# A change to a kernel

A Trainium2 kernel in raw Bass. Each change is traced through the code before it is run; then its result is given, and at the end why.

## The inputs

From the reference program:

~~~python
D_MODEL = 1024
BATCH = 1
SEQ = 2048
DEPTH = 1
D_G = D_MODEL // 4
N_GROUPS = 5
D_MIX = N_GROUPS * D_G
N_SUB = 4
HEAD_DIM = D_G // N_SUB
CONV_A = 3
CONV_D = 31
CHUNK = 128
POOL_WINDOWS = (2, 4, 8, 16)
MEM_LEN = 256
LN_EPS = 1e-5
DEEPNORM_ALPHA = (2.0 * DEPTH) ** 0.25
DEEPNORM_BETA = (8.0 * DEPTH) ** -0.25
SPLIT_SIZES = (D_G, D_G, D_G, D_G, D_G, D_G, D_G, D_G, D_G, D_MIX)
D_IN = sum(SPLIT_SIZES)
SPLIT_OFFSETS = tuple(int(o) for o in np.cumsum(SPLIT_SIZES)[:-1])
N_META = 16
GRID_W = 64
Q_BLOCK = 128
ROPE_THETA = 10000.0
MLA_HEADS = 4
Q_LORA = 256
KV_LORA = 128
NOPE_DIM = 128
ROPE_DIM = 64
V_DIM = 128
QK_DIM = NOPE_DIM + ROPE_DIM
GQA_HEADS = 4
GQA_KV_HEADS = 2
GQA_DIM = 128
AXIAL_HALF = GQA_DIM // 2
MLA_WIDTH = MLA_HEADS * V_DIM
GQA_WIDTH = GQA_HEADS * GQA_DIM
MIX_WIDTH = MLA_WIDTH + GQA_WIDTH
IN_SPLITS = (Q_LORA, KV_LORA, ROPE_DIM, GQA_HEADS * GQA_DIM, GQA_KV_HEADS * GQA_DIM, GQA_KV_HEADS * GQA_DIM)
IN_COLS = sum(IN_SPLITS)
def setup_inputs(seed=0):
    out = dict(first_inputs(seed))
    for name, value in second_inputs(seed + 1).items():
        if name != "x":
            out[name + "_2"] = value
    return out
def setup_inputs(seed=0):
    import zlib
    import numpy as np
    out = dict(_drawn_inputs(seed))
    spreads = {}
    factors = {'sg_ln_g': 5.808,
     'sg_ln_b': 6.113,
     'sg_b': 3.312,
     'pool_scale': 2.736,
     'cc_dw_b': 3.941,
     'cc_ln_g': 3.944,
     'cc_ln_b': 3.445,
     'g_q_gqa_2': 3.469,
     'g_k_gqa_2': 3.15,
     'b_router_2': 3.089,
     'b_gate_up_2': 8.0,
     'b_down_2': 6.446,
     'ln2_b_2': 2.85}
    for name, (base, spread) in spreads.items():
        noise = np.random.default_rng([zlib.crc32(name.encode()), seed]).standard_normal(out[name].shape)
        drawn = base * np.exp(spread * noise) if base else spread * noise
        out[name] = __import__('jax').numpy.asarray(drawn.astype(out[name].dtype))
    for name, factor in factors.items():
        out[name] = (out[name] * factor).astype(out[name].dtype)
    return out
~~~

## The kernel

This version passes the check below. Parts that the changes do not touch are left out, as marked.

~~~python
import itertools
from contextlib import ExitStack, nullcontext
import numpy as np
import concourse.bass as bass
from concourse import mybir
ALU = mybir.AluOpType
ACT = mybir.ActivationFunctionType
AX = mybir.AxisListType.X
F32 = mybir.dt.float32
F32R = mybir.dt.float32r
I32 = mybir.dt.int32
U32 = mybir.dt.uint32
S = 2048
D = 1024
# ... lines 15 to 19 left out
GT = 52
# ... lines 21 to 25 left out
SQK_M = 192 ** -0.5
SQK_G = 128 ** -0.5
PC_CONVA, PC_DW, PC_DWB, PC_CLG, PC_CLB, PC_PS, PC_GQA, PC_GKV = 0, 6, 68, 70, 72, 74, 76, 78
# ... lines 29 to 37 left out
        at, held = {}, {}
# ... lines 39 to 44 left out
class Steps:
    def __init__(self, nc, name, names, since=None):
        self.sem = since.sem if since else nc.alloc_semaphore(name)
        self.n = since.last if since else 0
# ... lines 49 to 51 left out
    def step(self, *name):
        self.n += 1
        assert self.value[name] == self.n, (name, self.value[name], self.n)
        return self.sem, 1
    def at(self, *name):
        return self.sem, self.value[name]
class Loads:
    def __init__(self, nc, name, since=None):
        self.sem = since.sem if since else nc.alloc_semaphore(name)
        self.n = self.base = since.n if since else 0
# ... lines 62 to 64 left out
    def at(self, n):
        return self.sem, self.base + 16 * n
class Gate:
    def __init__(self, nc):
        self.over = {e: nc.alloc_semaphore(f"over_{e}") for e in ("pe", "dve", "act", "pool", "sp")}
        self.junk = nc.alloc_sbuf_tensor("junk", [128, 16], F32)
# ... lines 71 to 74 left out
def meet(nc, G):
# ... lines 76 to 79 left out
    nc.tensor.sem_inc(G.over["pe"], 1)
    nc.sync.sem_inc(G.over["sp"], 1)
# ... lines 82 to 89 left out
def mixer_stage(nc, A, banks, yTd, ident, eps_ln, ctx):
    M = Stage()
    M.A, M.yTd, M.ident, M.eps = A, yTd, ident, eps_ln
    def sb(name, shape, dt=F32):
        return ctx.enter_context(nc.sbuf_tensor("m_" + name, shape, dt))
# ... lines 95 to 136 left out
    M.ps, M.full = banks.ap, banks.full
# ... lines 138 to 177 left out
    M.bank = banks.turns(proj, (0, 1, 2)) | banks.turns(misc, (3, 4, 5, 6, 7))
    M.v, M.a, M.g = Steps(nc, "steps_vector", v), Steps(nc, "steps_scalar", a), Steps(nc, "steps_pool", g)
    M.const, M.kv = Loads(nc, "m_const"), Loads(nc, "m_kv")
# ... lines 181 to 187 left out
    at = M.place[M.groups[n]]
# ... lines 189 to 205 left out
    sp, A = nc.sync, M.A
# ... lines 207 to 239 left out
    pe, ps, full, bank, v, a, g = nc.tensor, M.ps, M.full, M.bank, M.v, M.a, M.g
    def opened(key):
        b, _, before = bank[key]
# ... lines 243 to 369 left out
def mixer_act(nc, M):
    act, ps, v, a, A = nc.scalar, M.ps, M.v, M.a, M.A
# ... lines 372 to 402 left out
    def weigh(c, m):
# ... lines 404 to 406 left out
        for h in range(4):
            p = ps[M.bank[("s", c, m, h % 2)][0]]
            t = act.activation(M.pe_[:, h, :], p[:, (h // 2) * 256:(h // 2 + 1) * 256], ACT.Exp,
                               bias=nb[:, h:h + 1], scale=0.125, accum_out=sm[:, h:h + 1])
# ... lines 411 to 435 left out
    for c in range(4):
# ... lines 437 to 488 left out
        act.activation(M.tmp[:, 0, :], p[:, :], ACT.Sqrt, bias=M.eps[:], scale=1.0).then_inc(*a.step("var", c))
        for j in range(2):
            p = product("pool", c, j)
            act.activation(M.yT[:, 4 + j, :], p[:, :], ACT.Copy, scale=M.pc[:, PC_PS + j:PC_PS + j + 1]).then_inc(*a.step("pool", c, j))
# ... lines 493 to 497 left out
        for j in range(2):
            act.activation(M.acc[:, j, :], M.acc[:, j, :], ACT.Silu, bias=M.pc[:, PC_CLB + j:PC_CLB + j + 1],
                           scale=M.pc[:, PC_CLG + j:PC_CLG + j + 1]).then_inc(*a.step("silu", c, j))
        split(c, 9)
        act.wait_ge(*v.at("gag", c, 3))
        act.activation(M.st[:, 48:52], M.st[:, 41:48:2], ACT.Sqrt, bias=M.eps[:], scale=1.0).then_inc(*a.step("gsd", c))
# ... lines 504 to 522 left out
    dve, ps, v, a, g = nc.vector, M.ps, M.v, M.a, M.g
# ... lines 524 to 707 left out
def join_stage(nc, A, banks, yTd, h0d, w2r, eps_ln, since, ctx):
    J = Stage()
    J.A, J.yTd, J.h0d, J.w2r, J.eps = A, yTd, h0d, w2r, eps_ln
    def sb(name, shape, dt=F32):
        return ctx.enter_context(nc.sbuf_tensor("j_" + name, shape, dt))
# ... lines 713 to 718 left out
    J.LN = sb("LN", [128, 4, 1024])
# ... lines 720 to 722 left out
    J.ps, J.full = banks.ap, banks.full
# ... lines 724 to 726 left out
    g = [("mul", -1, 1), ("add", -1, 1)]
    for i in range(17):
# ... lines 729 to 738 left out
        g += [("mul", i, 0)] if now else []
        g += [("mul", i - 1, 1), ("add", i - 1, 1)] if back else []
    J.bank = banks.turns([("out", i, n) for i in range(16) for n in range(2)], tuple(range(8)))
    J.v, J.a, J.g = Steps(nc, "", v, since.v), Steps(nc, "", a, since.a), Steps(nc, "", g, since.g)
# ... lines 743 to 750 left out
    sp, A = nc.sync, J.A
# ... lines 752 to 785 left out
    pe, ps, v = nc.tensor, J.ps, J.v
    def opened(i, n):
        b, _, before = J.bank[("out", i, n)]
# ... lines 789 to 815 left out
def join_act(nc, J):
    act, a, v = nc.scalar, J.a, J.v
    for i, n in enumerate(("ln_emb_g_2", "ln_emb_b_2", "ln_g", "ln_b")):
        act.dma_start(J.LN[:, (2, 3, 0, 1)[i], :], bcast(J.A[n], 1024)).then_inc(*J.lnld.more())
# ... lines 820 to 827 left out
    def deviation(i, q):
        z = J.st[0:NM if i < 0 else 128, i % 2, q]
        act.wait_ge(*v.at("ag", i, q))
        act.activation(z[:, 14:15], z[:, 13:14], ACT.Sqrt, bias=J.eps[0:NM if i < 0 else 128, :], scale=1.0).then_inc(*a.step("sd", i, q))
# ... lines 832 to 844 left out
def join_dve(nc, J):
# ... lines 846 to 875 left out
    for i in range(17):
# ... lines 877 to 885 left out
        if i >= 1:
            y = J.x[:, (i - 1) % 3]
            dve.wait_ge(*g.at("mul", i - 1, 0))
            dve.tensor_tensor(y, y, J.LN[:, 1, :], ALU.add).then_inc(*v.step("first", i - 1, 1))
# ... lines 890 to 897 left out
def join_pool(nc, J):
    pool, g, v = nc.gpsimd, J.g, J.v
    pool.wait_ge(J.lnld.sem, J.lnld.n)
    def scale(i, q, x):
        n = NM if i < 0 else 128
        pool.wait_ge(*v.at("ts", i, q))
        pool.tensor_tensor(x, x, J.LN[0:n, 2 * q, :], ALU.mult).then_inc(*g.step("mul", i, q))
        if q:
            pool.wait_ge(*g.at("mul", i, q))
            pool.tensor_tensor(x, x, J.LN[0:n, 3, :], ALU.add).then_inc(*g.step("add", i, q))
    scale(-1, 1, J.h0[0:NM, 1])
    for i in range(17):
        if i < 16:
            scale(i, 0, J.x[:, i % 3])
        if i >= 1:
            scale(i - 1, 1, J.h0[:, (i - 1) % 2])
# ... lines 914 to 917 left out
def project_stage(nc, A, banks, h0d, qTd, kTd, vd, w2r, early, ident, eps_rms, since, ctx):
    P = Stage()
    P.A, P.h0d, P.qTd, P.kTd, P.vd, P.ident, P.eps = A, h0d, qTd, kTd, vd, ident, eps_rms
    def sb(name, shape, dt=F32):
        return ctx.enter_context(nc.sbuf_tensor("p_" + name, shape, dt))
# ... lines 923 to 943 left out
    P.ps, P.full = banks.ap, banks.full
# ... lines 945 to 962 left out
    P.bank = banks.turns(z, (0, 1, 2, 3, 4)) | banks.turns(b, (5, 6, 7))
    P.a, P.v, P.g = Steps(nc, "", a, since.a), Steps(nc, "", v, since.v), Steps(nc, "", g, since.g)
    P.const = Loads(nc, "p_const")
# ... lines 966 to 974 left out
    sp, A = nc.sync, P.A
# ... lines 976 to 1015 left out
    pe, ps, v, a, g, ident = nc.tensor, P.ps, P.v, P.a, P.g, P.ident
    def opened(*key):
        b, _, before = P.bank[key]
# ... lines 1019 to 1110 left out
def project_act(nc, P):
    act, ps, a, v, st = nc.scalar, P.ps, P.a, P.v, P.st
# ... lines 1113 to 1129 left out
    for n, _, r, whole in P.tiles:
        before = None
# ... lines 1132 to 1147 left out
        if whole:
            act.activation(st[0:r, 8:9], st[0:r, 0:1], ACT.Sqrt, bias=P.eps[0:r, :], scale=1.0 / 256).then_inc(*a.step("sd1", n))
        act.activation(st[0:r, 9:16], st[0:r, 1:8], ACT.Sqrt, bias=P.eps[0:r, :], scale=1.0 / 128).then_inc(*a.step("sd", n))
# ... lines 1151 to 1154 left out
        if whole:
            act.activation(P.an[0:r, 0:256], p[0:r, 0:256], ACT.Copy, scale=st[0:r, 16:17]).then_inc(*a.step("aq", n))
        act.activation(P.an[0:r, 256:384], p[0:r, 256:384], ACT.Copy, scale=st[0:r, 17:18]).then_inc(*a.step("ak", n))
# ... lines 1158 to 1160 left out
        for k in range(0 if whole else 2, 3):
            t = act.activation(P.aT[:, k, 0:r], p[:, k * 128:k * 128 + r], ACT.Copy, scale=P.pc[:, k:k + 1])
# ... lines 1163 to 1185 left out
    dve, ps, a, v, g, st = nc.vector, P.ps, P.a, P.v, P.g, P.st
# ... lines 1187 to 1265 left out
    pool, g, v, A = nc.gpsimd, P.g, P.v, P.A
# ... lines 1267 to 1300 left out
class Early:
    def __init__(self, nc):
        with ExitStack() as life:
            def sb(name, shape, dt=F32):
                return life.enter_context(nc.sbuf_tensor("a_" + name, shape, dt))
# ... lines 1306 to 1313 left out
        with ExitStack() as life:
            raw = life.enter_context(nc.sbuf_tensor("r_raw", [128, 2, 8, 512], F32, side="right"))
            life.enter_context(nc.sbuf_tensor("a_front", [128, 26608 // 4], F32))
# ... lines 1317 to 1322 left out
    def rotated(self, nc, ctx):
        self.KR = ctx.enter_context(nc.sbuf_tensor("a_KR", [128, 2, L], F32R, side="right"))
# ... lines 1325 to 1329 left out
        for to, h in ((self.K0, 0), (self.KR, 4)):
            sp.dma_start(to[:, :, 15 * 128:S].bitcast(F32), kTd[:, h, :, 15 * 128:S].rearrange("z p n -> p z n")).then_inc(*on.more())
def attend_stage(nc, A, banks, qTd, kTd, vd, od, ident, early, ctx):
    P = Stage()
    P.A = A
    P.early = early
    P.qTd, P.kTd, P.vd, P.od, P.ident = qTd, kTd, vd, od, ident
    def sb(name, shape, dt=F32):
        return ctx.enter_context(nc.sbuf_tensor("a_" + name, shape, dt))
# ... lines 1339 to 1342 left out
    P.QR = ctx.enter_context(nc.sbuf_tensor("a_QR", [128, 2, S], F32R, side="right"))
# ... lines 1344 to 1346 left out
    P.ps, P.full = banks.ap, banks.full
# ... lines 1348 to 1372 left out
    P.bank = banks.turns(s, (0, 1, 2, 3, 4)) | banks.turns(t, (5, 6)) | banks.turns(o, (7,))
# ... lines 1374 to 1396 left out
    sp, qTd, kTd, vd = nc.sync, P.qTd, P.kTd, P.vd
# ... lines 1398 to 1455 left out
    pe, ps, v, a, ident = nc.tensor, P.ps, P.v, P.a, P.ident
    def opened(*key):
        b, _, before = P.bank[key]
# ... lines 1459 to 1523 left out
def attend_act(nc, P):
    act, ps, v, a = nc.scalar, P.ps, P.v, P.a
    for m in range(P.N + 6):
# ... lines 1527 to 1532 left out
        for what, n, c in by_turns(m):
# ... lines 1534 to 1542 left out
            if what == "s" and n < P.N:
# ... lines 1544 to 1550 left out
                act.activation(P.P[:, n % 2, lo:lo + w], p[:, 0:w], ACT.Exp, bias=P.sc[:, n % 2, 6:7],
                               scale=SQK_M if P.steps[n][0] < 4 else SQK_G,
                               accum_out=P.sc[:, n % 2, 8 + c:9 + c]).then_inc(*a.step("s", n, c))
def attend_dve(nc, P):
    dve, ps, v, a = nc.vector, P.ps, P.v, P.a
# ... lines 1556 to 1604 left out
def route_stage(nc, A, banks, h0d, od, h1d, sumd, tabd, R, W, ident, eps_ln, eps_rms, since, ctx):
    P = Stage()
    P.A, P.h0d, P.od, P.h1d, P.sumd, P.tabd, P.R, P.ident, P.eps_ln, P.eps_rms = A, h0d, od, h1d, sumd, tabd, R, ident, eps_ln, eps_rms
    def sb(name, shape, dt=F32):
        return ctx.enter_context(nc.sbuf_tensor("o_" + name, shape, dt))
# ... lines 1610 to 1616 left out
    P.LN = sb("LN", [128, 2, 1024])
    P.br = sb("br", [128, 32])
    P.erow = sb("erow", [128, 32])
    P.before = sb("before", [128, 128])
# ... lines 1621 to 1643 left out
    P.C = sb("C", [128, 32])
# ... lines 1645 to 1649 left out
    P.ps, P.full = banks.ap, banks.full
# ... lines 1651 to 1659 left out
    for i in range(18):
# ... lines 1661 to 1677 left out
        g += [("mul", i), ("add", i)] if now else []
    b += [("cnt",), ("tab",)]
    v += [("end", k) for k in range(34)]
    P.bank = banks.turns(b, tuple(range(8)))
    P.a, P.v, P.g = Steps(nc, "", a, since.a), Steps(nc, "", v, since.v), Steps(nc, "", g, since.g)
    P.const, P.tab0, P.scat = (Loads(nc, "o_" + n) for n in ("const", "zt", "scatter"))
# ... lines 1684 to 1687 left out
def route_sync(nc, P):
    sp, A, v = nc.sync, P.A, P.v
# ... lines 1690 to 1699 left out
    for d in (P.h1d, P.sumd):
        sp.dma_start(d[S:S + 128, :], P.zrow[:]).then_inc(*P.tab0.more())
    for i in range(16):
# ... lines 1703 to 1709 left out
        for d in (P.h1d, P.sumd):
# ... lines 1711 to 1714 left out
    pe, ps, v, a, g, ident = nc.tensor, P.ps, P.v, P.a, P.g, P.ident
    def opened(*key):
        b, _, before = P.bank[key]
# ... lines 1718 to 1776 left out
def route_act(nc, P):
    act, ps, v, a = nc.scalar, P.ps, P.v, P.a
# ... lines 1779 to 1781 left out
    def norms(i):
# ... lines 1783 to 1791 left out
        act.activation(z[:, 2:4], z[:, 0:2], ACT.Sqrt, bias=P.eps_rms[:], scale=1.0 / 512).then_inc(*a.step("sd", i))
# ... lines 1793 to 1805 left out
    for i in range(18):
# ... lines 1807 to 1814 left out
        if i < 16:
            act.wait_ge(*v.at("ag", i))
            act.activation(P.sl_[:, 14:15], P.sl_[:, 13:14], ACT.Sqrt, bias=P.eps_ln[:], scale=1.0).then_inc(*a.step("lsd", i))
        if i + 2 < 16:
            norms(i + 2)
        if 1 <= i < 17:
            ex = P.ex[:, (i - 1) % 2]
            act.wait_ge(*v.at("neg", i - 1))
            act.activation(ex[:, 0:4], ex[:, 0:4], ACT.Exp, bias=ex[:, 4:5], scale=1.0, accum_out=ex[:, 5:6]).then_inc(*a.step("exp", i - 1))
def route_dve(nc, P):
    dve, ps, v, a, g, R = nc.vector, P.ps, P.v, P.a, P.g, P.R
# ... lines 1826 to 1843 left out
            dve.tensor_tensor(P.oTl[:, i % 2, ks, :].rearrange("p a b -> p (a b)"), ps[P.bank[("to", i, hf)][0]][:, :],
                              P.oTh[:, i % 2, ks, :].rearrange("p a b -> p (a b)").bitcast(F32), ALU.subtract).then_inc(*v.step("to", i, hf))
# ... lines 1846 to 1851 left out
    def norm(i):
# ... lines 1853 to 1865 left out
        link(dve.tensor_copy(P.C[:], p[:, 0:32]), "C", i)
# ... lines 1867 to 1907 left out
    for i in range(18):
# ... lines 1909 to 1912 left out
        if i < 16:
            residual(i, 1)
            norm(i)
# ... lines 1916 to 1959 left out
def route_pool(nc, P):
    pool, A, v, g, R = nc.gpsimd, P.A, P.v, P.g, P.R
    pool.dma_start(P.LN[:, 0, :], bcast(A["ln1_g_2"], 1024)).then_inc(*P.const.more())
    pool.dma_start(P.LN[:, 1, :], bcast(A["ln1_b_2"], 1024)).then_inc(*P.const.more())
# ... lines 1964 to 1971 left out
    for i in range(18):
        if i < 16:
            x = P.h1[:, i % 3]
            pool.wait_ge(*v.at("ts", i))
            pool.tensor_tensor(x, x, P.LN[:, 0, :], ALU.mult).then_inc(*g.step("mul", i))
            pool.wait_ge(*g.at("mul", i))
            pool.tensor_tensor(x, x, P.LN[:, 1, :], ALU.add).then_inc(*g.step("add", i))
# ... lines 1979 to 1993 left out
def experts_stage(nc, A, banks, h1d, sumd, tabd, R, ident, ctx):
    E = Stage()
    E.A, E.h1d, E.sumd, E.tabd, E.R, E.ident = A, h1d, sumd, tabd, R, ident
    def sb(name, shape, dt=F32):
        return ctx.enter_context(nc.sbuf_tensor("e_" + name, shape, dt))
# ... lines 1999 to 2002 left out
    E.G, E.T = banks.ap[0:5], banks.ap[5:8]
    E.raw = R.raw[:].rearrange("p c k n -> p c (k n)")
    E.wh = sb("wh", [128, 2, 2048], F32R)
    E.wl = sb("wl", [128, 2, 2048], F32R)
    E.bg = sb("bg", [16, 128])
    E.bgT = sb("bgT", [128, 16])
    E.one = sb("one", [128, 16])
    E.bd = sb("bd", [128, 1024])
    E.own = sb("own", [128, 4, 2], I32)
    sb("even", [128, 88])
    E.idx, E.hx = R.idx, R.hx
    E.hT = sb("hT", [128, 2, 8, 512], F32R)
    E.aTh = sb("aTh", [128, 8, 512], F32R)
    E.aTl = sb("aTl", [128, 8, 512], F32R)
    E.gate = sb("gate", [128, 512])
    E.up = sb("up", [128, 2, 512])
    E.Y = sb("Y", [128, 4, 1024])
    E.junk = sb("junk", [128, 8])
    E.raw_full, E.raw_in, E.raw_free = R.raw_full, sem("raw_in"), sem("raw_free")
    E.hi_full = sem("hi_full")
    E.w_full, E.w_free = sem("w_full"), sem("w_free")
    E.bg_full, E.bg_free = sem("bg_full"), sem("bg_free")
    E.bd_full, E.bd_free = sem("bd_full"), sem("bd_free")
    E.idx_full, E.rows_in = R.idx_full, R.rows_in
    E.hx_full, E.hx_free = sems("hx_full", 4), sems("hx_free", 4)
    E.t_full, E.t_hi, E.t_free = sems("t_full", 3), sems("t_hi", 3), sems("t_free", 3)
    E.hT_full = sems("hT_full", 4)
    E.aT_full, E.bias_full = sem("aT_full"), sem("bias_full")
    E.g_full, E.g_free = sems("g_full", 5), sems("g_free", 5)
    E.bias_in, E.l_in = sem("bias_in"), sem("l_in")
    E.glu, E.sig, E.a_full, E.a_hi = sem("glu"), sem("sig"), sem("a_full"), sem("a_hi")
    E.out_full, E.y_full, E.out_free = sems("out_full", 4), sems("y_full", 4), sems("out_free", 4)
    E.own_in, E.own_full, E.summed = sem("own_in"), sem("own_full"), sem("summed")
    E.dv, E.warmed = sem("dv"), sem("warmed")
    return E
def take(eng, s, n=1):
    eng.wait_ge(s, n)
    eng.sem_inc(s, -n)
def product_bank(c, b):
    return b if b or c % 2 == 0 else 4
def rows_bank(b, hf):
    return (2 * b + hf) % 3
WIDTHS = (192, 224, 256, 352, 432, 512)
TAKEN = (192, 256, 432, 512)
BOTH = 256
def by_width(eng, m, program, widths):
    if len(widths) == 1:
        program(widths[0])
        return
    n = len(widths) // 2
    with eng.If(m <= widths[n - 1]):
        by_width(eng, m, program, widths[:n])
    with eng.If(m > widths[n - 1]):
        by_width(eng, m, program, widths[n:])
def present(eng, r, b):
    return eng.If(r > b) if b else nullcontext()
SWIGLU_ALPHA = 1.702
def groups(E, eng):
    return eng.Fori(0, eng.value_load(E.R.ngr, min_val=1, max_val=GT - 1))
def entry(E, eng, row, q, lo, hi):
    return eng.value_load(E.R.tab[row:row + 1, bass.ds(q, 1)], min_val=lo, max_val=hi)
class Ahead:
    def __init__(self, E, eng, name):
        self.E, self.eng = E, eng
        self.now, self.next, self.last, self.rows = (eng.alloc_register(f"e_{name}_{n}") for n in ("now", "next", "last", "rows"))
        for reg, row, q in ((self.now, 1, 0), (self.next, 1, 1), (self.rows, 4, 0)):
            eng.reg_mov(reg, entry(E, eng, row, q, 0, 512 if row == 4 else 4))
    def group(self):
        snap = self.eng.snap
        return snap(self.now, min_val=1, max_val=4), snap(self.next, min_val=0, max_val=4), snap(self.rows, min_val=0, max_val=512)
    def look(self, q):
        self.eng.reg_mov(self.rows, entry(self.E, self.eng, 4, q + 1, 0, 512))
        self.eng.reg_mov(self.last, entry(self.E, self.eng, 1, q + 2, 0, 4))
    def move(self):
        self.eng.reg_mov(self.now, self.eng.snap(self.next, min_val=0, max_val=4))
        self.eng.reg_mov(self.next, self.eng.snap(self.last, min_val=0, max_val=4))
def experts_sync(nc, E):
    sp, A = nc.sync, E.A
    def landed(c):
        take(sp, E.raw_full[c % 2], 16)
        sp.sem_inc(E.raw_in, 1)
    def weights(c, src):
        take(sp, E.raw_free)
        sp.dma_start(E.raw[:, c % 2], src).then_inc(E.raw_full[c % 2], 16)
        landed(c)
    def bias(e):
        sp.dma_start(E.bg[:], A["bgu"][bass.ds(e, 1), :].rearrange("o (t p) -> (o t) p", p=128)).then_inc(E.bg_full, 16)
    bias(entry(E, sp, 0, 0, 0, NE - 1))
    landed(0)
    landed(1)
    with groups(E, sp) as q:
        e = entry(E, sp, 0, q, 0, NE - 1)
        en = entry(E, sp, 0, q + 1, 0, NE - 1)
        for c in range(6):
            if c == 0:
                take(sp, E.bg_free)
                bias(en)
            if c == 2:
                take(sp, E.bd_free)
                sp.dma_start(E.bd[:], A["bdn"][bass.ds(e, 1), :].broadcast_to([128, 1024])).then_inc(E.bd_full, 16)
            d = (c + 2) % 6
            src = A["wgu"][bass.ds(e if c < 2 else en, 1), d] if d < 4 else A["wdn"][bass.ds(e, 1), d - 4]
            weights(d, src.rearrange("o p n -> p (o n)"))
def experts_pool(nc, E):
    pool = nc.gpsimd
    def places(row):
        return E.tabd[bass.ds(row, 512), :].rearrange("(j p) o -> p j o", p=128)
    def gather(r, b):
        with pool.If(r > b):
            take(pool, E.hx_free[b])
            pool.indirect_dma_start(out=E.hx[:, b, :], out_offset=None, in_=E.h1d,
                                    in_offset=bass.IndirectOffsetOnAxis(ap=E.idx[:, b, 0:1], axis=0)).then_inc(E.rows_in[b], 16)
            pool.reg_mov(fetched[b], pool.snap(fetched[b], min_val=0, max_val=16 * GT) + 16)
    def gathered(r, b):
# ... lines 2117 to 2127 stand in the diff
    kept = {n: pool.alloc_register("e_" + n) for n in names}
    fetched = [pool.alloc_register(f"e_fetched{b}") for b in range(4)]
    for x in (kept["r2"], kept["blk2"]):
        pool.reg_mov(x, 0)
    for x in fetched:
        pool.reg_mov(x, 16)
    for b in range(4):
        pool.wait_ge(E.rows_in[b], 16)
    first = entry(E, pool, 1, 0, 1, 4)
    for n, value in (("r1", first), ("row1", entry(E, pool, 2, 0, 0, NE * CAP - 512)), ("blk1", entry(E, pool, 3, 0, 0, 4 * GT))):
        pool.reg_mov(kept[n], value)
    for b in range(4):
        with present(pool, first, b):
            take(pool, E.hx_free[b])
            pool.sem_inc(E.hx_full[b], 1)
    with pool.Fori(0, pool.value_load(E.R.ngr, min_val=1, max_val=GT - 4) + 1) as q:
        r = entry(E, pool, 1, q + 1, 0, 4)
        row = entry(E, pool, 2, q + 1, 0, NE * CAP - 512)
        r1, row1, blk1, r2, blk2 = (pool.snap(kept[n], min_val=0, max_val=m)
                                    for n, m in zip(names, (4, NE * CAP - 512, 4 * GT, 4, 4 * GT)))
        pool.dma_start(E.idx[:], places(row), allow_slow_non_contiguous=True).then_inc(E.idx_full, 16)
        pool.wait_ge(E.idx_full, q * 16 + 32)
        blk = entry(E, pool, 3, q + 1, 0, 4 * GT)
        for b in range(4):
            gather(r, b)
# ... lines 2153 to 2159 stand in the diff
            pool.sem_inc(E.own_full, 1)
        for n, value in zip(names, (r, row, blk, r1, blk1)):
            pool.reg_mov(kept[n], value)
def experts_pe(nc, E):
    pe, ident = nc.tensor, E.ident
    for s in E.hx_free:
        pe.sem_inc(s, 1)
    pe.sem_inc(E.w_free, 1)
    def rows(b, hf):
        t = rows_bank(b, hf)
        if hf == 0:
            take(pe, E.hx_full[b])
        take(pe, E.t_free[t])
        for k in range(4):
            x = pe.transpose(E.T[t][:, k * 128:(k + 1) * 128], E.hx[:, b, (4 * hf + k) * 128:(4 * hf + k + 1) * 128], ident[:])
        x.then_inc(E.t_full[t], 1)
    def bias():
        take(pe, E.bg_full, 16)
        take(pe, E.t_free[2])
        pe.transpose(E.T[2][:, 0:16], E.bg[:, :], ident[0:16, 0:16]).then_inc(E.bias_full, 1)
    def gate_up(v, blocks):
        narrower = max((w for w in WIDTHS if w < v), default=0)
        for b in range((v + 127) // 128):
            with present(pe, blocks, b) if 128 * b > narrower else nullcontext():
                take(pe, E.hT_full[b])
        with pe.Fori(0, 4):
            for j, z in itertools.product(range(2), range(2)):
                p = E.G[2 * j + z]
                take(pe, E.g_free[2 * j + z])
                both = p[:, :].rearrange("p (y n) -> p y n", y=2)[:, :, 0:min(v, 256)]
                for k in range(8):
                    if z == 0 and k % 4 == 0:
                        take(pe, E.w_full)
                    wh, wl = (w[:, j, (2 * k + z) * 128:(2 * k + z + 1) * 128] for w in (E.wh, E.wl))
                    if v <= BOTH:
                        t = pe.matmul(both, wh, E.hT[:, :, k, 0:v], start=(k == 0), stop=False)
                    else:
                        t = pe.matmul(p[:, 0:v], wh, E.hT[:, 0, k, 0:v], start=(k == 0), stop=False)
                    if z == 0 and k == 0:
                        t.then_inc(E.w_free, 1)
                    if v > BOTH:
                        pe.matmul(p[:, 0:v], wh, E.hT[:, 1, k, 0:v], start=False, stop=False)
                    t = pe.matmul(p[:, 0:v], wl, E.hT[:, 0, k, 0:v], start=False, stop=(k == 7))
                t.then_inc(E.g_full[2 * j + z], 1)
    def down(c, h, b, rn):
        g = product_bank(c, b)
        if h == 0:
            take(pe, E.g_free[g])
        n = 2 * (c - 4) + h
        for k in range(4):
            if b == 0 and k % 2 == 0:
                take(pe, E.w_full)
            if b == 0 and k == 0 and c == 4:
                take(pe, E.aT_full, 2 if h else 4)
            if b == 0 and k >= 2 and n == 1:
                take(pe, E.aT_full)
            if b == 0 and k == 0 and n == 0:
                bias()
            if b == 0 and k % 2 == 1:
                with pe.If(rn > n):
                    rows(n, k // 2)
            for m, (x, y) in enumerate(((E.aTh, E.wh), (E.aTh, E.wl), (E.aTl, E.wh))):
                t = pe.matmul(E.G[g][:, :], x[:, 4 * h + k, b * 128:(b + 1) * 128], y[:, h, k * 512:(k + 1) * 512],
                              start=(h == k == m == 0), stop=(h == 1 and k == 3 and m == 2))
                if b == k == m == 0:
                    t.then_inc(E.w_free, 1)
        if h:
            t.then_inc(E.g_full[g], 1)
    ahead = Ahead(E, pe, "pe")
    first, _, _ = ahead.group()
    for b in range(4):
        with present(pe, first, b):
            rows(b, 0)
            rows(b, 1)
    bias()
    with groups(E, pe) as q:
        r, rn, m = ahead.group()
        by_width(pe, m, lambda v: gate_up(v, r), WIDTHS)
        for c, h in itertools.product((4, 5), range(2)):
            for b in range(4):
# ... lines 2240 to 2244 left out
def experts_act(nc, E):
# ... lines 2246 to 2248 left out
    def rows(b, rn):
        with act.If(rn > b):
            for hf in range(2):
                t = rows_bank(b, hf)
                take(act, E.t_full[t])
                act.copy(E.hT[:, 0, 4 * hf:4 * hf + 4, b * 128:(b + 1) * 128],
                         E.T[t][:, :].rearrange("p (k n) -> p k n", k=4)).then_inc(E.t_hi[t], 1)
# ... lines 2256 to 2262 left out
    def gate_up(v):
        act.reg_mov(slot, 1)
        with act.Fori(0, 4) as c:
            now = act.snap(slot, min_val=0, max_val=1)
            raw = E.raw[:, bass.ds(now, 1), :].rearrange("p o n -> p (o n)")
            for j in range(2):
                y = E.up[:, j, 0:v]
                if v <= BOTH:
                    for z, to in ((0, E.gate[:, 0:v]), (1, y)):
                        take(act, E.g_full[2 * j + z])
                        act.activation(to, E.G[2 * j + z][:, 256:256 + v], ACT.Identity,
                                       bias=E.bgT[:, bass.ds(c * 4 + (2 * z + j), 1)], scale=1.0).then_inc(E.l_in, 1)
                high(j, 0, raw)
                take(act, E.glu)
                act.activation(E.gate[:, 0:v], E.gate[:, 0:v], ACT.Silu, scale=SWIGLU_ALPHA).then_inc(E.sig, 1)
# ... lines 2278 to 2281 left out
    def scale(c, b):
        take(act, E.out_full[b])
        y = E.Y[:, b, (c - 4) * 512:(c - 3) * 512]
        t = act.activation(y, y, ACT.Copy, scale=E.own[:, b, 1:2].bitcast(F32))
# ... lines 2286 to 2293 left out
    with groups(E, act) as q:
# ... lines 2295 to 2308 left out
        for b in range(4):
            with present(act, r, b):
                scale(4, b)
# ... lines 2312 to 2315 left out
        for b in range(4):
            with present(act, r, b):
                scale(5, b)
        ahead.move()
def experts_dve(nc, E):
    dve, junk = nc.vector, E.junk
    for s in E.g_free + E.t_free + E.out_free:
        dve.sem_inc(s, 1)
# ... lines 2324 to 2334 left out
    def rows(b, rn):
        with dve.If(rn > b):
            for hf in range(2):
# ... lines 2338 to 2340 left out
                low(E.hT[:, 1, ks, qs], E.T[t][:, :].rearrange("p (k n) -> p k n", k=4), E.hT[:, 0, ks, qs]).then_inc(E.t_free[t], 1)
            over(E.hT_full[b])
            over(E.hx_free[b])
    def bias():
        take(dve, E.bias_full)
        link(dve.tensor_tensor(E.bgT[:], E.T[2][:, 0:16], E.one[:], ALU.add))
        dve.sem_inc(E.t_free[2], 1)
        dve.sem_inc(E.bg_free, 1)
        dve.sem_inc(E.bias_in, 1)
# ... lines 2350 to 2355 left out
    def gate_up(v):
        dve.reg_mov(slot, 1)
        with dve.Fori(0, 4) as c:
            now = dve.snap(slot, min_val=0, max_val=1)
            raw = E.raw[:, bass.ds(now, 1), :].rearrange("p o n -> p (o n)")
            for j in range(2):
                p, q = E.G[2 * j], E.G[2 * j + 1]
                x, y = E.gate[:, 0:v], E.up[:, j, 0:v]
                if v <= BOTH:
                    for part, b in ((x, p), (y, q)):
                        take(dve, E.l_in)
                        dve.tensor_tensor(part, part, b[:, 0:v], ALU.add).then_inc(E.dv, 1)
                    take(dve, E.dv, 2)
                    dve.tensor_scalar(x, x, 7.0, None, ALU.min).then_inc(E.glu, 1)
                    link(dve.tensor_scalar(y, y, 8.0, None, ALU.min))
                else:
                    take(dve, E.g_full[2 * j])
                    dve.tensor_scalar(x, p[:, 0:v], E.bgT[:, bass.ds(c * 4 + j, 1)], 7.0, ALU.add, ALU.min).then_inc(E.glu, 1)
                    take(dve, E.g_full[2 * j + 1])
                    link(dve.tensor_scalar(y, q[:, 0:v], E.bgT[:, bass.ds(c * 4 + (2 + j), 1)], 8.0, ALU.add, ALU.min))
                dve.sem_inc(E.g_free[2 * j], 1)
                dve.sem_inc(E.g_free[2 * j + 1], 1)
                lows(j, 0, raw)
                take(dve, E.sig)
                dve.scalar_tensor_tensor(out=y, in0=y, scalar=-6.0, in1=x, op0=ALU.max, op1=ALU.mult).then_inc(E.a_full, 1)
                lows(j, 1, raw)
                take(dve, E.a_hi)
                ah, al = (a[:, bass.ds(c * 2 + j, 1), 0:v].rearrange("p o n -> p (o n)") for a in (E.aTh, E.aTl))
                low(al, y, ah).then_inc(E.aT_full, 1)
            dve.reg_mov(slot, now * -1 + 1)
    def outcome(c, b):
        g = product_bank(c, b)
        take(dve, E.g_full[g])
        if c == 4:
            take(dve, E.out_free[b])
        dve.scalar_tensor_tensor(out=E.Y[:, b, (c - 4) * 512:(c - 3) * 512], in0=E.G[g][:, :], scalar=1.0 / SWIGLU_ALPHA, in1=E.bd[:, (c - 4) * 512:(c - 3) * 512],
                                 op0=ALU.mult, op1=ALU.add).then_inc(E.out_full[b], 1)
        over(E.g_free[g])
    was = dve.alloc_register("e_was")
    dve.reg_mov(was, 0)
    ahead = Ahead(E, dve, "dve")
    first, _, _ = ahead.group()
    dve.memset(E.one[:], 0.0).then_inc(E.dv, 1)
    take(dve, E.dv)
    for c in range(4):
        dve.memset(E.one[:, 4 * c + 2:4 * c + 4], 1.0).then_inc(E.dv, 1)
    take(dve, E.dv, 4)
    for i in range(2):
        lows(0, i, E.raw[:, 0])
    for b in range(4):
        rows(b, first)
    bias()
    link(dve.memset(E.gate[:], 0.0))
    for x in (E.aTh, E.aTl):
        link(dve.tensor_copy(x[:], E.gate[:].unsqueeze(1).to_broadcast([128, 8, 512])))
    with groups(E, dve) as q:
        left = dve.snap(was, min_val=0, max_val=4)
        r, rn, m = ahead.group()
        for b in range(4):
            with dve.If(left > b):
                outcome(5, b)
        over(E.bd_free)
        for i in range(2):
            lows(1, i, E.raw[:, 0])
        by_width(dve, m, gate_up, TAKEN)
        bias()
        rows(0, rn)
        for i in range(2):
            lows(0, i, E.raw[:, 1])
        rows(1, rn)
        take(dve, E.bd_full, 16)
        for b in range(4):
            with present(dve, r, b):
                outcome(4, b)
        for i in range(2):
            lows(1, i, E.raw[:, 1])
        ahead.look(q)
        rows(2, rn)
        for i in range(2):
            lows(0, i, E.raw[:, 0])
        rows(3, rn)
        dve.reg_mov(was, r)
        ahead.move()
    left = dve.snap(was, min_val=0, max_val=4)
# ... lines 2440 to 2447 stand in the diff
    C.LN = sb("LN", [128, 2, 1024])
    C.y = sb("y", [128, 6, 1024])
    C.o = sb("o", [128, 4, 1024])
    C.st = sb("st", [128, 3, 32])
    a, v, g = [], [], []
    for i in range(18):
        if i < 16:
            v += [("st0", i), ("st1", i), ("ag", i)]
# ... lines 2456 to 2465 stand in the diff
    C.outst = [Loads(nc, "", s) for s in since.h1st + [since.tab0]]
    return C
def norm_sync(nc, C):
# ... lines 2469 to 2482 stand in the diff
def norm_act(nc, C):
    act, v, a = nc.scalar, C.v, C.a
    act.dma_start(C.LN[:, 0, :], bcast(C.A["ln2_g_2"], 1024)).then_inc(*C.const.more())
    act.dma_start(C.LN[:, 1, :], bcast(C.A["ln2_b_2"], 1024)).then_inc(*C.const.more())
    for i in range(17):
        if i < 16:
            z = C.st[:, i % 3, :]
            act.wait_ge(*v.at("ag", i))
            act.activation(z[:, 14:15], z[:, 13:14], ACT.Sqrt, bias=C.eps[:], scale=1.0).then_inc(*a.step("sd", i))
# ... lines 2492 to 2500 stand in the diff
        ins.then_inc(*v.step(*name))
        dve.wait_ge(*v.at(*name))
    for i in range(18):
        if i < 16:
# ... lines 2505 to 2511 stand in the diff
        if 1 <= i < 17:
# ... lines 2513 to 2531 stand in the diff
    G = Gate(nc)
    eps_ln, eps_rms, eps_sum = (G.junk[:, j:j + 1] for j in (5, 6, 7))
    h0d = nc.dram_tensor("h0d", (L, D), F32).ap()
    yTd = nc.dram_tensor("yTd", (8, 128, 10, 256), F32).ap()
    qTd = nc.dram_tensor("qTd", (2, 10, 128, S), F32).ap()
    kTd = nc.dram_tensor("kTd", (2, 7, 128, L), F32).ap()
    vd = nc.dram_tensor("vd", (6, 128, NT, 2, 128), F32).ap()
    od = nc.dram_tensor("od", (S, D), F32).ap()
    h1d = nc.dram_tensor("h1d", (S + 128, D), F32).ap()
    sumd = nc.dram_tensor("sumd", (S + 128, D), F32).ap()
    tabd = nc.dram_tensor("tabd", (NE * CAP, 2), I32).ap()
    ready = nc.alloc_semaphore("ready")
    nc.sync.dma_start(ident[:], A["ident"]).then_inc(ready, 16)
    nc.vector.memset(eps_ln, LN_EPS).then_inc(ready, 1)
    nc.vector.memset(eps_rms, RMS_EPS).then_inc(ready, 1)
    nc.vector.memset(eps_sum, LN_EPS / ALPHA ** 2).then_inc(ready, 1)
    nc.vector.memset(G.junk[:, 0:5], 0.0).then_inc(ready, 1)
    for eng in (nc.tensor, nc.vector, nc.scalar, nc.gpsimd):
        eng.wait_ge(ready, 20)
    with ExitStack() as ctx:
        M = mixer_stage(nc, A, banks, yTd, ident, eps_ln, ctx)
        mixer_sync(nc, M)
        mixer_act(nc, M)
        mixer_pool(nc, M)
        mixer_pe(nc, M)
        mixer_dve(nc, M)
        meet(nc, G)
    keys = ExitStack()
    early = Early(nc)
    with nc.sbuf_tensor("w2r", [128, 8, 1472], F32) as w2r:
        with ExitStack() as ctx:
            J = join_stage(nc, A, banks, yTd, h0d, w2r, eps_ln, M, ctx)
            join_sync(nc, J)
            join_act(nc, J)
            join_pool(nc, J)
            join_pe(nc, J)
            join_dve(nc, J)
            meet(nc, G)
        early.rotated(nc, keys)
        with ExitStack() as ctx:
            P = project_stage(nc, A, banks, h0d, qTd, kTd, vd, w2r, early, ident, eps_rms, J, ctx)
            project_sync(nc, P)
            project_pool(nc, P)
            project_pe(nc, P)
            project_act(nc, P)
            project_dve(nc, P)
            meet(nc, G)
    with ExitStack() as ctx:
        F = attend_stage(nc, A, banks, qTd, kTd, vd, od, ident, early, ctx)
        attend_sync(nc, F)
        attend_pe(nc, F)
        attend_act(nc, F)
        attend_dve(nc, F)
        meet(nc, G)
    keys.close()
    R = Route(nc, early.raw)
    with ExitStack() as ctx:
        T = route_stage(nc, A, banks, h0d, od, h1d, sumd, tabd, R, early, ident, eps_ln, eps_rms, P, ctx)
        route_sync(nc, T)
        route_pool(nc, T)
        route_pe(nc, T)
        route_act(nc, T)
        route_dve(nc, T)
        meet(nc, G)
    with ExitStack() as ctx:
        E = experts_stage(nc, A, banks, h1d, sumd, tabd, R, ident, ctx)
        experts_sync(nc, E)
        experts_pool(nc, E)
        experts_pe(nc, E)
        experts_act(nc, E)
# ... lines 2602 to 2608 stand in the diff
        norm_dve(nc, C)
def host_arrays(x, mem, w_in, conv_a_w, sg_ln_g, sg_ln_b, sg_w, sg_b, pool_w, pool_scale, cc_dw_w, cc_dw_b,
                cc_ln_g, cc_ln_b, cc_pw_w, w_kv, w_out, ln_g, ln_b, meta_tokens_2, ln_emb_g_2, ln_emb_b_2,
                w_in_2, g_q_a_2, w_q_b_2, g_kv_a_2, w_kv_b_2, g_q_gqa_2, g_k_gqa_2, g_o_mla_2, g_o_gqa_2,
                w_o_2, ln1_g_2, ln1_b_2, w_router_2, b_router_2, w_gate_up_2, b_gate_up_2, w_down_2,
                b_down_2, ln2_g_2, ln2_b_2):
    def kp(w):
        k = w.shape[0] // 128
        return np.ascontiguousarray(w.reshape(k, 128, -1).transpose(1, 0, 2))
    def cols(v):
        return v.reshape(-1, 128).T
    A = {}
    A["x"] = x[0]
    A["xT"] = kp(x[0].T)
    A["memT"] = kp(mem[0].T)
    A["w1"] = np.ascontiguousarray(w_in[0].reshape(8, 128, 14, 256).transpose(2, 1, 0, 3))
    A["wkv"] = kp(w_kv[0])
    A["wout"] = kp(w_out[0])
    A["sgw"] = np.ascontiguousarray(sg_w[0].transpose(2, 0, 1))
    A["sgb"] = np.ascontiguousarray(np.repeat(sg_b[0], 64, axis=0).reshape(2, 128, 128).transpose(1, 0, 2))
    bd = np.zeros((128, 2, 128), pool_w.dtype)
    for g in range(4):
        lo = 64 * (g % 2)
        bd[lo:lo + 64, g // 2, lo:lo + 64] = pool_w[0, g]
    A["poolw"] = bd
    A["pw"] = kp(cc_pw_w[0])
    A["pc"] = np.ascontiguousarray(np.concatenate(
        [cols(conv_a_w[0]), cols(cc_dw_w[0]), cols(cc_dw_b[0]), cols(cc_ln_g[0]), cols(cc_ln_b[0]),
         cols(pool_scale[0]), cols(g_q_a_2[0]), cols(g_kv_a_2[0])], axis=1))
    for n, v in (("sg_ln_g", sg_ln_g), ("sg_ln_b", sg_ln_b), ("ln_g", ln_g), ("ln_b", ln_b),
                 ("g_q_gqa_2", g_q_gqa_2), ("g_k_gqa_2", g_k_gqa_2), ("ln1_g_2", ln1_g_2), ("ln1_b_2", ln1_b_2),
                 ("ln2_g_2", ln2_g_2), ("ln2_b_2", ln2_b_2), ("b_router_2", b_router_2)):
        A[n] = v[0]
    A["g_o"] = np.concatenate([g_o_mla_2[0], g_o_gqa_2[0]])
    A["ln_emb_g_2"], A["ln_emb_b_2"] = ln_emb_g_2, ln_emb_b_2
    A["meta"] = meta_tokens_2
    A["w2"] = kp(w_in_2[0])
    A["wqb"] = kp(w_q_b_2[0])
    A["wkvb"] = w_kv_b_2[0]
    A["wo2"] = kp(w_o_2[0])
    A["wr"] = kp(w_router_2[0])
    gu = w_gate_up_2[0].reshape(32, 8, 128, 4, 2, 128, 2)
    A["wgu"] = np.ascontiguousarray(gu.transpose(0, 3, 2, 4, 1, 6, 5)).reshape(32, 4, 128, 4096)
    A["bgu"] = np.ascontiguousarray(b_gate_up_2[0].reshape(32, 4, 256, 2).transpose(0, 1, 3, 2)).reshape(32, 2048)
    A["wdn"] = np.ascontiguousarray(w_down_2[0].reshape(32, 8, 128, 2, 512).transpose(0, 3, 2, 1, 4)).reshape(32, 2, 128, 4096)
    A["bdn"] = b_down_2[0]
    return A
def shape_constants():
    C = {}
    f = np.float32
    C["onm"] = np.full((128, 128), 1.0 / 256, f)
    i = np.arange(128)
    C["tri"] = (i[:, None] <= i[None, :]).astype(f)
    C["ident"] = np.eye(128, dtype=f)
    C["before"] = (i[:, None] < i[None, :]).astype(f)
    prc = np.zeros((128, 2, 17), f)
    for g, w in enumerate((2, 4, 8, 16)):
        lo = 64 * (g % 2)
        prc[lo:lo + 64, g // 2, 0:16] = f(1) / np.minimum(np.arange(16) + 1, w).astype(f)
        prc[lo:lo + 64, g // 2, 16] = 1.0 / w
    C["prc"] = prc
    t = np.arange(S)
    pos = np.concatenate([t + NM, np.arange(NM)])
    row = np.concatenate([t // 64, np.full(NM, -1)])
    col = np.concatenate([t % 64, np.arange(NM)])
    def rope(p_, dim):
        inv = f(10000.0) ** (-np.arange(0, dim, 2, dtype=f) / f(dim))
        ang = p_.astype(f)[:, None] * inv[None, :].astype(f)
        return np.cos(ang).astype(f), np.sin(ang).astype(f)
    c1, s1 = rope(pos, 64)
    cr, sr = rope(row, 64)
    cc, sc = rope(col, 64)
    R = np.concatenate([c1, c1, -s1, s1, cr, cr, cc, cc, -sr, sr, -sc, sc], axis=1)
    pad = np.zeros((17 * 128 - L, R.shape[1]), f)
    C["rope"] = np.ascontiguousarray(np.concatenate([R, pad]).reshape(17, 128, 384))
    C["qcol"] = np.arange(128, dtype=f).reshape(128, 1)
    C["erow"] = np.broadcast_to(np.arange(32, dtype=f), (128, 32)).copy()
    C["thr"] = np.broadcast_to(np.arange(1, 16, dtype=f) * 128, (128, 15)).copy()
    C["tokid"] = np.ascontiguousarray(np.arange(S, dtype=np.int32).reshape(16, 128).T)
    return C
# ... lines 2689 to 2697 left out
    A = {k[3:]: nc.dram_tensor(k, v.shape, _mybir.dt.from_np(v.dtype), kind="ExternalInput").ap()
         for k, v in arrays.items()}
# ... lines 2700 to 2703 left out
~~~

## The check

Each version is built for the chip and then run in the instruction-level simulator with its race detector on. The run must end, and the outputs must be finite and agree with the reference within bounds. A version can fail by a data race, a semaphore race, a deadlock, NaN or inf, wrong values, a read of memory that it has not written, or a refusal by the build. The simulator fills memory that was never written with NaN and refuses most reads of bytes that still belong to an earlier tile.

## Change 1, to the kernel above

~~~diff
--- before.py
+++ after.py
@@ -2117,11 +2117,13 @@
         with pool.If(r > b):
             pool.wait_ge(E.rows_in[b], pool.snap(fetched[b], min_val=16, max_val=16 * GT))
             pool.sem_inc(E.hx_full[b], 1)
-    def add(r, blk, b):
+    def add(r, b):
         with pool.If(r > b):
             take(pool, E.y_full[b])
             pool.indirect_dma_start(out=E.sumd, out_offset=bass.IndirectOffsetOnAxis(ap=E.own[:, b, 0:1], axis=0),
                                     in_=E.Y[:, b, :], in_offset=None, compute_op=ALU.add).then_inc(E.summed, 16)
+    def added(r, blk, b):
+        with pool.If(r > b):
             pool.wait_ge(E.summed, blk * 16 + (16 * b + 16))
             pool.sem_inc(E.out_free[b], 1)
     names = ("r1", "row1", "blk1", "r2", "blk2")
@@ -2153,7 +2155,9 @@
         for b in range(4):
             gathered(r, b)
         for b in range(4):
-            add(r2, blk2, b)
+            add(r2, b)
+        for b in range(4):
+            added(r2, blk2, b)
         with pool.If(r1 > 0):
             pool.dma_start(E.own[:], places(row1), allow_slow_non_contiguous=True).then_inc(E.own_in, 16)
             pool.wait_ge(E.own_in, q * 16 + 16)
@@ -2440,8 +2444,9 @@
     for b in range(4):
         with dve.If(left > b):
             outcome(5, b)
-def norm_stage(nc, A, sumd, out, eps, since, ctx):
+def norm_stage(nc, A, banks, sumd, out, eps, since, ctx):
     C = Stage()
+    C.ps = banks.ap
     C.A, C.sumd, C.out, C.eps = A, sumd, out, eps
     def sb(name, shape, dt=F32):
         return ctx.enter_context(nc.sbuf_tensor("c_" + name, shape, dt))
@@ -2456,10 +2461,10 @@
             a += [("sd", i)]
         if 1 <= i < 17:
             v += [("rs", i - 1), ("mr", i - 1)]
-            a += [("norm", i - 1)]
-            g += [("mul", i - 1)]
+            a += [("norm", i - 1, 0), ("norm", i - 1, 1)]
+            g += [("add", i - 1, 0), ("add", i - 1, 1)]
         if i >= 2:
-            v += [("add", i - 2)]
+            v += [("mul", i - 2, 0), ("mul", i - 2, 1)]
     C.a, C.v, C.g = Steps(nc, "", a, since.a), Steps(nc, "", v, since.v), Steps(nc, "", g, since.g)
     C.const = Loads(nc, "c_const")
     C.yld = [Loads(nc, "", s) for s in since.obld + since.hbld]
@@ -2469,14 +2474,14 @@
     sp = nc.sync
     def load(i):
         if i >= 6:
-            sp.wait_ge(*C.a.at("norm", i - 6))
+            sp.wait_ge(*C.a.at("norm", i - 6, 1))
         sp.dma_start(C.y[:, i % 6], C.sumd[i * 128:(i + 1) * 128, :]).then_inc(*C.yld[i % 6].more())
     for i in range(5):
         load(i)
     for i in range(16):
         if i + 5 < 16:
             load(i + 5)
-        sp.wait_ge(*C.v.at("add", i))
+        sp.wait_ge(*C.g.at("add", i, 1))
         sp.dma_start(C.out[i * 128:(i + 1) * 128, :], C.o[:, i % 4]).then_inc(*C.outst[i % 4].more())
     for s in C.outst:
         sp.wait_ge(s.sem, s.n)
@@ -2492,9 +2497,11 @@
         if i >= 1:
             z = C.st[:, (i - 1) % 3, :]
             act.wait_ge(*v.at("mr", i - 1))
-            if i >= 5:
-                act.wait_ge(*C.outst[(i - 1) % 4].at((i - 1) // 4))
-            act.activation(C.o[:, (i - 1) % 4], C.y[:, (i - 1) % 6], ACT.Identity, bias=z[:, 16:17], scale=z[:, 15:16]).then_inc(*a.step("norm", i - 1))
+            for n in range(2):
+                if i >= 5:
+                    act.wait_ge(*v.at("mul", i - 5, n))
+                act.activation(C.ps[2 * ((i - 1) % 4) + n][:, :], C.y[:, (i - 1) % 6, 512 * n:512 * n + 512], ACT.Identity,
+                               bias=z[:, 16:17], scale=z[:, 15:16]).then_inc(*a.step("norm", i - 1, n))
 def norm_dve(nc, C):
     dve, v, a = nc.vector, C.v, C.a
     def link(ins, *name):
@@ -2505,7 +2512,7 @@
             y, z = C.y[:, i % 6], C.st[:, i % 3, :]
             dve.wait_ge(*C.yld[i % 6].at(i // 6 + 1))
             if i >= 3:
-                dve.wait_ge(*a.at("norm", i - 3))
+                dve.wait_ge(*a.at("norm", i - 3, 1))
             dve.bn_stats(z[:, 0:6], y[:, 0:512]).then_inc(*v.step("st0", i))
             link(dve.bn_stats(z[:, 6:12], y[:, 512:1024]), "st1", i)
             dve.bn_aggr(z[:, 12:14], z[:, 0:12]).then_inc(*v.step("ag", i))
@@ -2513,19 +2520,24 @@
             z = C.st[:, (i - 1) % 3, :]
             dve.wait_ge(*a.at("sd", i - 1))
             link(dve.reciprocal(z[:, 15:16], z[:, 14:15]), "rs", i - 1)
-            dve.scalar_tensor_tensor(out=z[:, 16:17], in0=z[:, 12:13], scalar=-1.0, in1=z[:, 15:16],
-                                     op0=ALU.mult, op1=ALU.mult).then_inc(*v.step("mr", i - 1))
+            dve.tensor_scalar(z[:, 16:17], z[:, 12:13], -1.0, z[:, 15:16], ALU.mult, ALU.mult).then_inc(*v.step("mr", i - 1))
         if i >= 2:
-            o = C.o[:, (i - 2) % 4]
-            dve.wait_ge(*C.g.at("mul", i - 2))
-            dve.tensor_tensor(o, o, C.LN[:, 1, :], ALU.add).then_inc(*v.step("add", i - 2))
+            if i == 2:
+                dve.wait_ge(C.const.sem, C.const.n)
+            for n in range(2):
+                dve.wait_ge(*a.at("norm", i - 2, n))
+                if i >= 6 and n == 0:
+                    dve.wait_ge(*C.outst[(i - 2) % 4].at((i - 2) // 4))
+                dve.tensor_tensor(C.o[:, (i - 2) % 4, 512 * n:512 * n + 512], C.ps[2 * ((i - 2) % 4) + n][:, :], C.LN[:, 0, 512 * n:512 * n + 512],
+                                  ALU.mult).then_inc(*v.step("mul", i - 2, n))
 def norm_pool(nc, C):
     pool, g = nc.gpsimd, C.g
     pool.wait_ge(C.const.sem, C.const.n)
     for i in range(16):
-        o = C.o[:, i % 4]
-        pool.wait_ge(*C.a.at("norm", i))
-        pool.tensor_tensor(o, o, C.LN[:, 0, :], ALU.mult).then_inc(*g.step("mul", i))
+        for n in range(2):
+            o = C.o[:, i % 4, 512 * n:512 * n + 512]
+            pool.wait_ge(*C.v.at("mul", i, n))
+            pool.tensor_tensor(o, o, C.LN[:, 1, 512 * n:512 * n + 512], ALU.add).then_inc(*g.step("add", i, n))
 def build(nc, A, out):
     ident = nc.alloc_sbuf_tensor("ident", [128, 128], F32)
     banks = Banks(nc)
@@ -2602,7 +2614,7 @@
         experts_dve(nc, E)
         meet(nc, G)
     with ExitStack() as ctx:
-        C = norm_stage(nc, A, sumd, out, eps_sum, T, ctx)
+        C = norm_stage(nc, A, banks, sumd, out, eps_sum, T, ctx)
         norm_sync(nc, C)
         norm_act(nc, C)
         norm_pool(nc, C)
~~~

### Trace

1. Hunks in order.
- `add(r, blk, b)` is split. `add(r, b)` takes `y_full[b]` and issues the indirect accumulate of `E.Y[:, b, :]` into `E.sumd`, incrementing `E.summed` by 16. `added` waits on `E.summed` and increments `out_free[b]`.
- The loop body runs four `add`, then four `added`.
- `norm_stage` gains `banks` and `C.ps`.
- Step names: a `norm` has halves 0 and 1, g has `add` halves, v has `mul` halves.
- `norm_sync` waits on `a norm(i-6,1)` and `g add(i,1)`.
- `norm_act` writes PSUM banks `2*((i-1)%4)+n`.
- `norm_dve` changes its `norm` wait, turns "mr" into `tensor_scalar`, and multiplies from PSUM into `C.o`.
- `norm_pool` adds `LN[:, 1]` in halves.
- `build` passes `banks`.

2. Can batching the adds deadlock? `add` b takes `y_full[b]`, signalled after ScalarE's `scale(5, b)`, which needs `out_full[b]` from `outcome(5, b)`. `outcome` takes `out_free[b]` only `if c == 4`. The four chunk-5 outcomes of a group therefore need no new `out_free`, and neither do their scales. The next group's `outcome(4, b)` needs them, but it comes after all the previous group's `outcome(5, ...)` on VectorE. No cycle arises.

3. Count on `E.summed`. `blk2` is the number of blocks before the group. With blk2 = 0 and r2 = 3, the DMAs bring 16 each, 48 in total; `added` waits for 16, 32 and 48. With blk2 = 7 and r2 = 4 the waits are 128, 144, 160 and 176. The final total is always right. In the prologue r2 = 0, so neither part runs.

4. Who can meet the intermediate waits? Before, the order was DMA 0, wait 16, DMA 1, wait 32, so one DMA was in flight on this semaphore at a time. Now DMA 0, DMA 1 and DMA 2 are all issued before
`pool.wait_ge(E.summed, blk * 16 + (16 * b + 16))`
runs for b = 0. No wait on `summed` stands between them; `take(pool, E.y_full[b])` orders a DMA after its data only, not after its predecessor. The Trainium skill's DMA page says each of the 16 engines posts its own +1, and that two DMAs in flight sharing one semaphore let the wait pass before the first has landed. With 12 increments from DMA 0 and 4 from DMA 1, the value is 16 while four engines of DMA 0 are still working. The wait for 16 can be met by different increments.

5. Does anything depend on that wait? Next comes `pool.sem_inc(E.out_free[b], 1)`. VectorE's `outcome(4, b)` takes it and writes `E.Y[:, b, 0:512]`, which DMA 0 may still be reading. The early wait is a real guard. Could the VectorE write be held by something else? The next group's `outcome(4, 0)` also takes `g_full` and `bd_full`, from TensorE and sync; neither follows the Pool DMA. Nothing else closes it. The last `added` of a group sees the full total, so b = r2-1 is safe; any group with r2 above 1 has an exposed wait.

6. Is r2 above 1 reached? `present(..., r, b)` and a table value up to 4 show the multi-block case. With 2048 tokens and four softmax entries per token (`ex[:, 0:4]`), 8192 places over 32 experts average 256, which is two blocks. Multi-block groups must occur.

7. Do the accumulates collide in `sumd`? The skill says an accumulate beside another access of the same bytes can lose a write. A group serves one expert `e`, where a token should occupy one place, so full blocks name different rows. Only the final block of an expert should hold padding, aimed presumably at the 128 spare rows. The lines that fill `tabd` are left out. On actual rows the blocks look disjoint; on the whole `E.sumd` operand they would overlap. This is a possible data race, less firm than step 4.

8. `E.own` is reloaded after all `added`. The last of these waits for the total, so every DMA has read its offsets by then. Closed.

9. PSUM banks in norm. Tile t uses 2*(t%4)+n: tile 0 uses 0, 1; tile 3 uses 6, 7; tile 4 uses 0, 1 again. At i = 5, ScalarE waits `v.at("mul", 0, n)`, the reader of that bank. VectorE reads after `a.at("norm", i - 2, n)`. A bank is never shared by both engines at once. Output is 512 fp32, 2 KiB, one bank. `tensor_tensor` takes one PSUM input, LN from SBUF, which is legal. Earlier experts accesses end before `meet(nc, G)`.

10. Step order. VectorE at trip i: st0, st1, ag(i), rs, mr(i-1), mul(i-2, 0), mul(i-2, 1); the list matches. ScalarE: sd(i), norm(i-1, 0), norm(i-1, 1); it matches. At i = 17 only mul(15, n) remains. Pool: add(0,0), add(0,1) onwards; it matches.

11. Deadlock in norm? ScalarE trip i needs mul(i-5), done at VectorE trip i-3. VectorE mul(i-2) needs norm(i-2), at ScalarE trip i-1, which needs mr(i-2) from VectorE trip i-1. All point backward.

12. `C.o` reuse. At i = 6, tile 4 into slot 0, VectorE waits `outst[0].at(1)`, the store of tile 0. That store waited on `add(0, 1)`, whose count includes add(0,0). Half 1 follows the same wait on VectorE's queue. `LN[:, 0]` is guarded by the full `C.const` count at i = 2; Pool has its own wait for `LN[:, 1]`.

13. `C.y` and `C.st`. The load of tile 6 waits norm(0,1), whose count includes norm(0,0). `C.st` slot reuse waits norm(i-3,1), after both halves read columns 15 and 16. "mr" computes mean times -1 times rstd as before, and `link` waits for column 15. The arithmetic is still normalised value times g plus b.

14. Weighing. The norm rework closes throughout; its riskiest access, the ScalarE overwrite of a bank, closes on `act.wait_ge(*v.at("mul", i - 5, n))`. The firm fault is the intermediate wait on the shared `E.summed` with up to four DMAs in flight; it exists in every multi-block group and comes before any dependent overwrite of `Y`. The `sumd` overlap is a weaker rival for first place, and the values would probably come out right if DMAs happened to finish in order. The forecast is a semaphore race on `summed`.

Verdict before the run: it fails with a semaphore race (chance of passing: 22 in 100).

### Result

The version failed with a semaphore race.

~~~text
SemaphoreRace: Pool (I-32866) waits for semaphore $245 e_summed >= 16, which can be met by Pool (I-32829) (incremented it to 16) and also by Pool (I-32856) (incremented it to 64): on hardware the wait may pass after either.
~~~

## Trying a fix

Step 4 found it. `e_summed >= 16` is the b = 0 wait with `blk` 0; I-32829 brings 16, I-32856 brings 64, the fourth of a group's accumulates. The repair must wait for every accumulate issued: `blk + r` blocks. It needs no further semaphores.

~~~diff
--- before.py
+++ after.py
@@ -2125,5 +2125,5 @@
     def added(r, blk, b):
         with pool.If(r > b):
-            pool.wait_ge(E.summed, blk * 16 + (16 * b + 16))
+            pool.wait_ge(E.summed, blk * 16 + r * 16)
             pool.sem_inc(E.out_free[b], 1)
     names = ("r1", "row1", "blk1", "r2", "blk2")
~~~

Each wait now needs all increments issued so far, so no later accumulate can stand in for an earlier one, and the next group's accumulates follow the waits. All of the group's `take` calls on `y_full` precede the waits, so no cycle appears. Remaining risks are the sum of two runtime values in a wait, and the weaker rival of step 7: accumulates in flight together on `E.sumd`, which the first message may have hidden. Chance of passing: 68 in 100.

The patched version passed the check.

The run confirms that waiting for the group's full total removes the semaphore race, and that a sum of two runtime values builds as a wait value; the patched version was not run on a chip. The patch cures the fault and keeps the batched issue. It gives up the per-block release: `out_free[0]` now also waits for the group's later accumulates. Accumulates in flight together on `E.sumd` are still unordered among themselves.

## Why change 1 failed

The rule comes from the message and from the Trainium skill's DMA page: DMAs in flight that share a semaphore can fill each other's counts, so on that semaphore only the full total of what is in flight shows that a given one has landed. Before the change each `add` waited before the next DMA was issued, so one was in flight at a time. A chip can be harmed too: an early pass raises `out_free[b]`, and `outcome(4, b)` may overwrite `E.Y` while the DMA still reads it (not run).

The trace in hindsight. The trace's forecast was right. Steps 4 and 5 decided it, and both hold. Step 6's multi-block case is settled by the increment to 64, which shows four blocks. Step 7's suspicion, overlapping accumulates into `sumd`, rested on left-out lines and a guess about spare rows. The patched version still has those DMAs in flight together, so this check does not object; for a chip it stays open, resting on the rows that the unprinted lines put in `tabd`. The norm rework of steps 9 to 13 stands unchanged in the patched version.

To carry over. When DMAs that share one semaphore can be in flight together, check each wait value against every increment that can arrive before the wait passes: on that semaphore only the full total proves that any particular DMA has landed. For a wait for one DMA alone, use a semaphore that no other DMA in flight increments, or, as before the change, wait for that DMA before the next one on that semaphore is issued.
